# Two-layer modulated transformer with three attention branches and a feed-forward stage

A Trainium2 kernel in Tile, and a series of changes to it. Each change is traced through the code, then its result is given.

The kernel runs two layers over 512 tokens. Each layer has modulated norms, three attention branches (`gla`, `da_attn`, `na_attn`), gates and a squared-ReLU feed-forward, and layer 1 stores only the first 256 columns. The weights given to `plan_w` arrive by DMA into `raw` tiles and are split into high and low F32R parts, so that TensorE forms each of their products from three matmuls in PSUM tags `s` and `g`; VectorE, ScalarE and GpSimd do the elementwise work. Most SBUF tiles come from one tag `u` with 61 slots. Python generators emit the instructions: `drive` chooses among them with the time estimates of `Plan`, and `done` keys hold a generator back until another has emitted what it reads. Tile adds the semaphores and gives each tile its slot at its first write.

## The inputs

The reference program's inputs, by name, type and shape:

~~~text
x: float32 [1, 256, 1024]
c: float32 [1, 1024]
ctx: float32 [1, 256, 1024]
c_ctx: float32 [1024]
w_mod: float32 [2, 1024, 6144]
b_mod: float32 [2, 6144]
norm1_g: float32 [2, 1024]
norm2_g: float32 [2, 1024]
w_in: float32 [2, 1024, 7712]
da_qn_g: float32 [2, 64]
da_kn_g: float32 [2, 64]
da_lambda: float32 [2, 4, 64]
da_subln_g: float32 [2, 128]
gla_a2: float32 [2, 2, 16, 256]
gla_a_b: float32 [2, 2, 256]
gla_gn_g: float32 [2, 128]
na_qn_g: float32 [2, 64]
na_kn_g: float32 [2, 64]
na_rpb: float32 [2, 8, 15, 31]
w_br_da: float32 [2, 512, 1024]
w_br_gla: float32 [2, 512, 1024]
w_br_na: float32 [2, 512, 1024]
w_out: float32 [2, 1024, 1024]
w_ff1: float32 [2, 1024, 4096]
w_ff2: float32 [2, 4096, 1024]
~~~

## The kernel

This version passes the check below. Parts that the changes do not touch are left out, as marked.

~~~python
import math
from contextlib import ExitStack
import numpy as np
import concourse.bacc as bacc
import concourse.bass as bass
import concourse.tile as tile
from concourse import bass_utils, mybir
from concourse.masks import make_identity
F32 = mybir.dt.float32
F32R = mybir.dt.float32r
I32 = mybir.dt.int32
U8 = mybir.dt.uint8
AF = mybir.ActivationFunctionType
ALU = mybir.AluOpType
AX = mybir.AxisListType
P = 128
D = 1024
KT = D // P
T = 256
NTOK = 512
DEPTH = 2
HD = 64
NH8 = 8
FF = 4 * D
EPS = 1e-6
GRID_W = 64
NA_KC = 16
NA_KR = 8
OFF_DQ, OFF_DK, OFF_DV = 0, 512, 1024
OFF_GQ, OFF_GV, OFF_GG, OFF_GA = 1536, 2048, 2560, 3072
OFF_NQ, OFF_NK, OFF_NV = 3104, 3616, 4128
OFF_GATE = (4640, 5664, 6688)
RS = -1.0 / 8192.0
SA_BMOD, SA_N1, SA_N2, SA_W = 0, 48, 56, 64
SB_GQ, SB_GQP, SB_GK, SB_GKP = 0, 64, 128, 192
SB_LAM = 256
SB_SUB, SB_GN, SB_NQ, SB_NK, SB_W = 512, 513, 514, 515, 516
INF = 1e9
NU, NRAW, NW, NWM = 61, 5, 5, 4
HO, HF, HL = 3, 4, 3
TAGS, BANKS = "gs", (4, 4)
DA_K, NA_K = 4, 6
ACT_BIAS, NORM_LATE = 0.3, (5.0, 2.0, 2.0, 5.0)
HOLD = 0
STAT_PAD = 0.0
FW = -1
REFINE = False
AHEAD = 2
MORE = 0, 3
LATE_MORE = (INF, 2, 2, 2, 2, 2)
HLTAG, HLD = "ssgggg", 3
HFTAG = "sggg"
MQS = 1
MOD_LATE = (1.0, 1.0)
SPLIT_LATE = (INF, 1.5, 0.5, 0.0, 0.0, 0.0)
MOD1_AFTER = (0, "ff1", 0)
FIXED = {"DVE": 0.068, "ACT": 0.1, "Pool": 0.045, "PE": 0.002}
PER = {"DVE": 1.04e-3, "ACT": 0.833e-3, "Pool": 2.3e-3, "PE": 1 / 2400}
LATENCY = {"DVE": 0.13, "ACT": 0.2, "Pool": 0.13, "PE": 0.25, "DMA": 2.0}
DMA_PER_BYTE = 2.9 / 2 ** 20
class Plan:
    def __init__(self):
        self.now = dict.fromkeys(("PE", "DVE", "ACT", "Pool", "DMA"), 0.0)
        self.wr, self.rd = {}, {}
    def ready(self, aps):
        return max((self.wr.get(x.tensor.name, 0.0) for x in aps), default=0.0)
    def touched(self, name):
        return max(self.wr.get(name, 0.0), self.rd.get(name, 0.0))
    def note(self, lane, op, args, kw):
        aps = [x for x in args[1:] if isinstance(x, bass.AP)]
        aps += [v for k, v in kw.items() if isinstance(v, bass.AP) and k != "accum_out"]
        out = args[0]
        width = lambda x: math.prod(x.shape[1:])
        n = width(out)
        if op == "dma_start":
            us = n * out.shape[0] * 4 * DMA_PER_BYTE
            self.now["DMA"] = max(self.now["DMA"], self.now["PE"]) + us
            self.wr[out.tensor.name] = max(self.now["DMA"], self.rd.get(out.tensor.name, 0.0) + us) + LATENCY["DMA"]
            return
        if lane == "PE":
            passes = 2 if op == "transpose" else 1 if aps[0].dtype == F32R else 4
            us = max(n, 64) * passes * PER["PE"] * out.shape[0] * aps[0].shape[0] / P ** 2 + FIXED["PE"]
        else:
            n = max(n, max((width(x) for x in aps), default=0))
            sb = lane == "DVE" and op in ("tensor_copy", "tensor_scalar", "memset") and \
                not any(x.tensor.name.startswith("ps") for x in aps)
            us = FIXED[lane] + n * PER[lane] * (0.5 if sb else 1)
            pointers = sum(width(x) == 1 for x in aps) if n > 1 else 0
            if lane == "ACT" and REFINE:
                us += 0.09 * (pointers + ("accum_out" in kw)) - (0.042 if aps[0].tensor.name.startswith("ps") else 0)
            elif lane == "ACT" and "accum_out" in kw:
                us += 0.09
            elif lane == "DVE" and REFINE and pointers:
                us += 0.06
        start = max(self.now[lane], self.ready(aps), self.rd.get(out.tensor.name, 0.0))
        end = start + us
        self.now[lane] = end
# ... lines 98 to 101 left out
class Lane:
    def __init__(self, plan, name, engine):
        self.plan, self.name, self.engine = plan, name, engine
    def __getattr__(self, op):
        f = getattr(self.engine, op)
        def call(*args, **kw):
            r = f(*args, **kw)
            self.plan.note(self.name, op, args, kw)
            return r
        return call
class Task:
    def __init__(self, gen):
        self.gen = gen
        self.need = lambda: 0.0
    def step(self):
        self.need = next(self.gen, None)
        return self.need is not None
def build(nc, tc, ctx, a):
    pl = Plan()
    V, S, G, PE = [Lane(pl, n, e) for n, e in (("DVE", nc.vector), ("ACT", nc.scalar), ("Pool", nc.gpsimd), ("PE", nc.tensor))]
    SP = Lane(pl, "DMA", nc.sync)
    MQ = SP if MQS else G
    now = pl.now
    MULT, ADD, SUB = ALU.mult, ALU.add, ALU.subtract
    ALL = [0, 1, 2, 3]
    uid = [0]
    def nm(s):
        uid[0] += 1
        return f"{s}_{uid[0]}"
    ctx.enter_context(tc.manual_schedule())
    cpool = ctx.enter_context(tc.tile_pool(name="cpool", bufs=1))
    pool = ctx.enter_context(tc.tile_pool(name="pool", bufs=1))
    ppool = ctx.enter_context(tc.tile_pool(name="ppool", bufs=1, space=bass.MemoryType.PSUM))
    def const(name, shape, dtype=F32):
        return cpool.tile(shape, dtype, name=name, tag=name)
    def u(name, dtype=F32):
        return pool.tile([P, 512], dtype, name=nm(name), tag="u", bufs=NU)
    def small(name, shape, bufs=2):
        return pool.tile(list(shape), F32, name=nm(name), tag=f"sm_{name}", bufs=bufs)
    PS = dict(zip(TAGS, BANKS))
    ring = {}
    def turn(t, tag, bufs):
        r = ring.setdefault(tag, [])
        if len(r) == bufs:
            pl.rd[t.tensor.name] = pl.touched(r.pop(0))
        r.append(t.tensor.name)
        return t
    def psum(tag):
        tag = tag if tag in PS else "s"
        return turn(ppool.tile([P, 512], F32, name=nm("ps" + tag), tag=tag, bufs=PS[tag]), tag, PS[tag])
    def buf(name, tag, width, bufs, dtype=F32):
        return turn(pool.tile([P, width], dtype, name=nm(name), tag=tag, bufs=bufs), tag, bufs)
    def need(*aps, ps=None, n=1, lane=None, late=1.0):
        def f():
            t = pl.ready(aps)
            if ps:
                tag = ps if ps in PS else "s"
                i = n - 1 - (PS[tag] - len(ring.get(tag, ())))
                if i >= 0:
                    t = max(t, pl.touched(ring[tag][i]))
            if lane:
                t = max(t, now[lane] - late)
            return t
        return f
    def after(key):
        return lambda: 0.0 if key in done else INF
    def mm(out, lhsT, rhs, start, stop):
        PE.matmul(out, lhsT, rhs, start=start, stop=stop)
    def act_first(act, dve, *ins):
        r = pl.ready(ins)
        return max(now["ACT"], r) + act <= max(now["DVE"], r) + dve + ACT_BIAS
    def copy(out, x, scale=None):
        n = math.prod(out.shape[1:])
        fast = 1 if x.tensor.name.startswith("ps") else 0.5
        if act_first(0.1 + n * PER["ACT"], 0.07 + fast * n * PER["DVE"], x):
            S.activation(out, x, AF.Copy, scale=1.0 if scale is None else scale)
        elif scale is None:
            V.tensor_copy(out, x)
        else:
            V.tensor_scalar(out, x, scale, None, MULT)
    def square(out, x):
        n = math.prod(out.shape[1:])
        if act_first(0.1 + n * PER["ACT"], 0.07 + n * PER["DVE"], x):
            S.activation(out, x, AF.Square)
        else:
            V.tensor_tensor(out, x, x, MULT)
    def rsqrt(dst, x, tmp):
        V.tensor_scalar(dst.bitcast(I32), x.bitcast(I32), -0.5, 1597463007.0, MULT, ADD)
        n = x.shape[-1]
        for thr in (3.0, 12.0, 768.0):
            if n <= 2:
                for i in range(n):
                    c = slice(i, i + 1)
                    V.scalar_tensor_tensor(tmp[:, c], dst[:, c], dst[:, c], x[:, c], MULT, MULT)
            else:
                V.tensor_tensor(tmp, dst, dst, MULT)
                V.tensor_tensor(tmp, tmp, x, MULT)
            V.scalar_tensor_tensor(dst, tmp, -thr, dst, ADD, MULT)
    plan = []
    st = {"load": 0, "split": 0, "cur": 0, "more": 0, "raw": 0, "room": 0, "hold": 0}
    raws, parts, held = {}, {}, []
    def plan_w(src, width=2048):
        plan.extend(src[:, i:i + 1024] for i in range(0, width, 1024))
    def load_weights():
        while st["load"] < len(plan) and st["raw"] < st["room"]:
            r = buf("raw", "raw", 1024, NRAW)
            SP.dma_start(r, plan[st["load"]])
            raws[st["load"]] = r
            st["load"] += 1
            st["raw"] += 1
    def split_weights(force=False):
        n = st["split"]
        if n == len(plan) or len(held) == NW + st["more"]:
            return False
# ... lines 216 to 223 left out
        held.append(held.count(False) == NW)
        cs = [slice(i * 512, (i + 1) * 512) for i in range(2)]
        if held[-1]:
            w = []
            for c in cs:
                w.append((u("xw", dtype=F32R), u("xw", dtype=F32R)))
                S.activation(w[-1][0], s[:, c], AF.Copy)
                V.tensor_tensor(w[-1][1], s[:, c], w[-1][0].bitcast(F32), SUB)
        else:
            h, lo = [buf(t, t, 1024, NW, F32R) for t in ("wh", "wl")]
            S.activation(h, s, AF.Copy)
            V.tensor_tensor(lo, s, h.bitcast(F32), SUB)
            w = [(h[:, c], lo[:, c]) for c in cs]
        parts[n] = (w[0][0], w[1][0], w[0][1], w[1][1])
        st["raw"] -= 1
        st["split"] += 1
        return True
    def refill():
        load_weights()
        while split_weights():
            load_weights()
    def piece():
        if st["split"] > st["cur"]:
            return 0.0
        load_weights()
        return pl.ready([raws[st["cur"]]]) if st["cur"] in raws else INF
    def take():
        while st["split"] <= st["cur"]:
            load_weights()
            assert split_weights(True)
        st["cur"] += 1
        return parts.pop(st["cur"] - 1)
    def retire():
        del held[0]
    jobs, done = [], set()
    def stream():
        while jobs:
            key, barrier, fn = jobs.pop(0)
            if barrier:
                yield after(barrier)
            yield from fn()
            done.add(key)
    def drive(tasks):
        tasks = [Task(t) for t in tasks]
        while True:
            refill()
            best = None
# ... lines 271 to 286 left out
    def rotate(gens, k):
        gens, live = iter(gens), []
        while True:
            while len(live) < k:
                g = next(gens, None)
# ... lines 292 to 294 left out
                if t.step():
                    live.append(t)
            if not live:
                return
            yield lambda: min(t.need() for t in live)
            t = min(live, key=lambda t: t.need())
            if not t.step():
                live.remove(t)
    ident = const("ident", [P, P])
    make_identity(nc, ident)
    ones = const("ones", [P, P])
    V.memset(ones, 1.0)
    rope = const("rope", [P, 2, 2, HD])
    tri = const("tri", [P, 4, P])
    ind = const("ind", [P, P])
    msk = const("msk", [P, 2, 4, P], U8)
    cc = const("cc", [P, KT, 2])
    sc = u("sc").rearrange("p (k n) -> p k n", n=32)[:, :KT]
    sa = [const(f"sa{l}", [P, SA_W]) for l in range(DEPTH)]
    mod = [[const(f"mod{l}{g}", [P, KT, 2]) if l or g > 1 else None for g in range(6)] for l in range(DEPTH)]
    m01 = const("m01", [P, KT, 2, 2])
    mod[0][0], mod[0][1] = m01[:, :, 0], m01[:, :, 1]
    scl = [[const(f"scl{l}{n}", [P, KT, 2]) for n in range(2)] for l in range(DEPTH)]
    def mod_scale(l, n, k0, k1):
        s = scl[l][n][:, k0:k1]
        g = sa[l][:, (SA_N1 if n == 0 else SA_N2) + k0:][:, 0:k1 - k0].unsqueeze(2).to_broadcast([P, k1 - k0, 2])
        V.scalar_tensor_tensor(s, mod[l][1 + 3 * n][:, k0:k1], 1.0, g, ADD, MULT)
    def mods_task():
        for l in range(DEPTH):
            yield after("consts" if l == 0 else MOD1_AFTER)
            groups = ((2, 4, 3, 5), range(6))[l]
            acc = {g: small("macc", [P, 2, KT, 2], 6) for g in groups}
            for ih in ((0,), (1,)) if l == 0 else ((0, 1),):
                cb = {}
                th = {}
                for i in ih:
                    for s in range(2):
                        cb[i, s], th[i, s] = u("cb"), u("cbt")
                        S.dma_start(cb[i, s], a["cr"][s, i].partition_broadcast(P))
                yield need(*cb.values(), lane="ACT")
                for k, c in cb.items():
                    S.activation(th[k], c, AF.Tanh, scale=0.5)
                    V.tensor_scalar(th[k], th[k], 0.5, 0.5, MULT, ADD)
                    G.tensor_tensor(c, c, th[k], MULT)
                todo = [(g, k, i) for g in groups for k in range(KT) for i in ih]
                loaded = []
                def load():
                    if todo:
                        g, k, i = todo.pop(0)
                        loaded.append((g, k, i, buf("wm", "wm", 512, NWM)))
                        MQ.dma_start(loaded[-1][3], a["w_mod"][l, g * KT + k, i])
                for _ in range(NWM):
                    load()
                while loaded:
                    g, k, i, w = loaded.pop(0)
                    for s in range(2):
                        yield need(w, cb[i, s], lane="DVE", late=MOD_LATE[l])
                        V.scalar_tensor_tensor(u("dump") if s == 0 else w, w, 1.0, cb[i, s], MULT, MULT,
                                               accum_out=acc[g][:, i, k, s:s + 1])
                    load()
                    if k == KT - 1 and i == 1:
                        yield need(acc[g], lane="DVE")
                        m = mod[l][g]
                        V.tensor_tensor(m, acc[g][:, 0], acc[g][:, 1], ADD)
                        b = sa[l][:, SA_BMOD + g * KT:SA_BMOD + (g + 1) * KT].unsqueeze(2).to_broadcast([P, KT, 2])
                        V.tensor_tensor(m, m, b, ADD)
                        if g in (1, 4):
                            mod_scale(l, g // 4, 0, KT)
                        done.add(("mod", l, g))
    def norm_stat(acc, k, xk, c):
        if k in (0, KT - 1):
            if len(acc) < (1 if k == 0 else 2):
                acc.append(u("sq"))
            S.activation(acc[-1][:, c], xk[:, c], AF.Square)
        else:
            sq = u("sq")
            S.activation(sq[:, c], xk[:, c], AF.Square)
            V.tensor_tensor(acc[0][:, c], acc[0][:, c], sq[:, c], ADD)
    def norm_sum(ps, acc, i, n, c0, c1):
        nt = (c1 - c0) // P
        for t in range(nt):
            mm(ps[:, t * P:(t + 1) * P], acc[:, c0 + t * P:c0 + (t + 1) * P], ones, i == 0 and t == 0,
               i == n - 1 and t == nt - 1)
    def norm_rms(ps, nt):
        ms = small("ms", [P, 4])
        V.tensor_scalar(ms[:, :nt], ps.rearrange("p (t c) -> p t c", c=P)[:, :nt, 0], 1.0 / D, EPS, MULT, ADD)
        r = small("nr", [P, 4])
        tmp = small("nt", [P, 4])
        rsqrt(r[:, :nt], ms[:, :nt], tmp[:, :nt])
        rb = u("rb").rearrange("p (t c) -> p t c", c=P)
        V.tensor_copy(rb[:, :nt], r[:, :nt].unsqueeze(2).to_broadcast([P, nt, P]))
        return rb
    def norm_bcast(rb, nt, tag):
        pb = psum(tag)
        for t in range(nt):
            mm(pb[:, t * P:(t + 1) * P], rb[:, t, :], ident, True, True)
        return pb
    def split_pair(name, ncol):
        if ncol <= 256:
            t = u(name, dtype=F32R)
            return t[:, :ncol], t[:, 256:256 + ncol]
        return u(name, dtype=F32R), u(name, dtype=F32R)
    def split(z, pair=None):
        h, lo = pair or split_pair("sp", z.shape[-1])
        copy(h, z)
        V.tensor_tensor(lo, z, h.bitcast(F32), SUB)
        return h, lo
    def norm_apply(l, n, x, pb, c0, c1, ncol, h, i, ready=lambda k: 0.0):
        parts_ = [(s, slice(max(c0, s * T), min(c1, (s + 1) * T))) for s in range(2) if max(c0, s * T) < min(c1, (s + 1) * T)]
        def first(k):
            y = u("hn")
            for s, c in parts_:
                V.scalar_tensor_tensor(y[:, c], x[k][:, c], scl[l][n][:, k, s:s + 1], pb[:, c.start - c0:c.stop - c0],
                                       MULT, MULT)
                S.activation(h[k][0][:, c], y[:, c], AF.Identity, bias=mod[l][3 * n][:, k, s:s + 1])
            return y
        last = None
        for k in range(KT + 1):
            y = None
            if k < KT:
                if len(h) == k:
                    h.append(split_pair("h", ncol))
                f = need(pb, x[k], lane="DVE", late=NORM_LATE[2 * l + n])
                yield lambda: max(f(), ready(k))
                y = first(k)
            if last is not None:
                hh, hl = h[k - 1]
                for s, c in parts_:
                    V.scalar_tensor_tensor(hl[:, c], last[:, c], mod[l][3 * n][:, k - 1, s:s + 1], hh[:, c].bitcast(F32),
                                           ADD, SUB)
                for j in i:
                    done.add((l, "h", n, k - 1, j))
            last = y
    def norm_task(l, n, x, acc, h, i, key, c0, c1, ncol, bcast=None):
        yield after(key)
        yield after(("mod", l, 3 * n))
# ... lines 431 to 445 left out
    def h_need(l, n, k, i, hk, *aps, **kw):
        f = need(*aps, **kw)
        return lambda: max(f(), pl.ready(hk[k])) if (l, "h", n, k, i) in done else INF
# ... lines 449 to 477 left out
    def chan_mm(ps, w, kk, rhs, c, first, last, to=None):
        wh, wl = [x[:, kk % 4 * P:(kk % 4 + 1) * P] for x in w[kk // 4::2]]
        rh, rl = [x[:, c] for x in rhs]
        o = ps[:, to or c]
        mm(o, wh, rh, first, False)
        mm(o, wh, rl, False, False)
        mm(o, wl, rh, False, last)
# ... lines 485 to 498 left out
    def scale_heads(out, z, r, width):
        g = 512 // width
        V.tensor_tensor(out.rearrange("p (g w) -> p g w", w=width), z.rearrange("p (g w) -> p g w", w=width),
                        r.unsqueeze(2).to_broadcast([P, g, width]), MULT)
    def to_y_tile(src, t0, j, gain, y):
        yield need(*src, ps="t")
        ps = psum("t")
        for s in range(2):
            PE.transpose(ps[:, s * P:(s + 1) * P], src[s][:, j * P:(j + 1) * P], ident)
        yh, yl = [x[:, t0 * P:(t0 + 2) * P] for x in y[j]]
        S.activation(yh, ps[:, :T], AF.Copy, scale=gain)
        V.scalar_tensor_tensor(yl, ps[:, :T], gain, yh.bitcast(F32), MULT, SUB)
# ... lines 511 to 523 left out
    def transpose_4(x):
        ps = psum("t")
        for i in range(4):
            PE.transpose(ps[:, i * P:(i + 1) * P], x[:, i * P:(i + 1) * P], ident)
        return ps
    def kq_heads(j, q, k, kgain, out):
# ... lines 530 to 543 left out
        done.add((id(out), j))
    def scores(pss, kq, t, k0, k1):
        c = slice(t * P, (t + 1) * P)
        kh, kl, qh, ql = kq
        for n, (x, y) in enumerate(((qh, kh), (qh, kl), (ql, kh))):
            for i, ps in enumerate(pss):
                r = slice(64 * i, 64 * i + 64)
                PE.matmul(ps, x[r, c], y[r, k0:k1], start=n == 0, stop=n == 2, tile_position=(64 * i, 0))
    def heads_units(q, k, kgain, lat, ctx, finish_):
        kq = {}
        order = [kq_heads(0, q, k, kgain, kq)]
        for j in range(4):
            if j < 3:
                order.append(kq_heads(j + 1, q, k, kgain, kq))
            left = [len(lat + ctx)]
            order += [counted(unit(j, kq, *w), left) for unit, *w in lat + ctx]
            order.append(finish_(j, left))
        return order
    def counted(g, left):
        yield from g
        left[0] -= 1
    def all_done(left):
        return lambda: INF if left[0] else 0.0
    def kq_need(kq, j, **kw):
        return lambda: need(*kq[j], **kw)() if len(kq.get(j, ())) == 4 else INF
# ... lines 569 to 612 left out
        def weigh(e, st_, c, sl_):
            s1, s2 = sl_
            V.reciprocal(st_[:, 4 + s1:5 + s1], st_[:, s1:s1 + 1])
            V.reciprocal(st_[:, 4 + s2:5 + s2], st_[:, s2:s2 + 1])
            cf = small("dcf", [P, 1], 8)
            V.scalar_tensor_tensor(cf, st_[:, 4 + s2:5 + s2], nlam, st_[:, s1:s1 + 1], MULT, MULT)
            V.scalar_tensor_tensor(e[0][:, c], e[1][:, c], cf, e[0][:, c], MULT, ADD)
# ... lines 620 to 682 left out
    def na_attn(L, y):
# ... lines 684 to 698 left out
        def bias(j):
            tbs[j] = []
            for i in range(2):
                b = u("tb")[:, :384]
                SP.dma_start(b, a["natb"][l, 2 * j + i])
                tbs[j].append(b)
        bias(0)
        def pv(po, pt, c0, m, v_, start, stop):
            for c in range(2):
                PE.matmul(po[64 * c:64 * c + 64], pt[:, c0 + 64 * c:c0 + 64 * c + 64], v_, start=start, stop=stop,
                          tile_position=(0, 64 * c))
# ... lines 710 to 739 left out
        def ctx_unit(j, kq):
# ... lines 741 to 746 left out
            es = [u("ne"), u("ne")]
            for i, ps in enumerate(pss):
                V.tensor_reduce(mx[:, 2 * i:2 * i + 2], ps.rearrange("p (t k) -> p t k", t=2), AX.X, ALU.max, negate=True)
                for t in range(2):
                    S.activation(es[i][:, t * T:(t + 1) * T], ps[:, t * T:(t + 1) * T], AF.Exp,
# ... lines 752 to 754 left out
            for e in es:
                yield need(e, ps="t")
                pts.append(u("pt"))
                copy(pts[-1], transpose_4(e))
            yield need(*pts, ps="o")
            po = psum("o")
            for t in range(2):
                for i, pt in enumerate(pts):
                    for m in range(2):
                        pv(po[:, t * P + i * HD:t * P + (i + 1) * HD], pt, (2 * t + m) * P, m,
# ... lines 765 to 767 left out
            for t in range(2):
                V.tensor_tensor(o[2 + t][:, 2 * j * HD:2 * (j + 1) * HD].rearrange("p (i d) -> p i d", i=2),
                                po[:, t * P:(t + 1) * P].rearrange("p (i d) -> p i d", i=2),
                                rc[:, 2 * t:2 * t + 2].unsqueeze(2).to_broadcast([P, 2, HD]), MULT)
        def pair_end(j, left):
            yield all_done(left)
            for t in range(0, nq, 2):
                yield from to_y_tile(o[t:t + 2], t, j, 0.5, y)
# ... lines 776 to 778 left out
    def gla(L, y):
        l, need_ctx, qk, v, sg = L["l"], L["need_ctx"], L["qk"], L["gv"], L["sg"]
        yield after((l, "ga"))
        gat, sb = L["gat"], L["sb"]
        ab, a2 = L["gl"]
        gain = small("ggain", [P, 1], 1)
        V.tensor_scalar(gain, sb[:, SB_GN:SB_GN + 1], 0.25 * RS, None, MULT)
        la, lt = [u("la") for _ in range(4)], [u("lt") for _ in range(4)]
        for t in range(4):
            yield need(gat, a2, ps="s")
            ps = psum("s")
            mm(ps, gat[:, t * P:(t + 1) * P], a2, True, True)
            V.tensor_tensor(la[t], ps, ab, ADD)
            V.scalar_tensor_tensor(lt[t], la[t], -1.0, la[t], MULT, ALU.min)
            S.activation(lt[t], lt[t], AF.Exp)
        yield need(*lt, lane="ACT")
        for t in (2, 3, 0, 1):
            S.activation(lt[t], lt[t], AF.Ln, bias=1.0)
        for t in (2, 3, 0, 1):
            V.scalar_tensor_tensor(la[t], la[t], 0.0, lt[t], ALU.min, SUB)
        yield after((l, "gv"))
        am0 = [u("amask") for _ in range(2)]
        for t in am0:
            G.memset(t, 0.0)
        hrd = lambda x: x.rearrange("p (h r d) -> p h r d", h=4, r=2)
        bc = lambda x: x.rearrange("p (h d) -> p h d", h=4).unsqueeze(2).to_broadcast([P, 4, 2, HD])
        state = [u("S"), None, None, u("S")]
        G.memset(state[0][0:64, :], 0.0)
        G.memset(state[3][64:128, :], 0.0)
        for stage in range(2):
            tl = (2, 3) if stage == 0 else (0, 1)
            outs = stage == 1 or need_ctx
            qeT, at, ds, dec = [None] * 2, [None] * 2, [None] * 2, [None] * 2
            def tile_steps(b, t):
                lat = la[t]
                yield need(lat, ps="s")
                pr = psum("s")
                for r in range(2):
                    mm(hrd(pr)[:, :, r], tri[:, 2 + r, :], hrd(lat)[:, :, r], True, True)
                kd = u("kd")
                S.activation(kd, pr, AF.Exp)
                V.tensor_tensor(hrd(kd), hrd(kd), bc(qk[t][:, 256:512]), MULT)
                yield need(lat, ps="t")
                pd = psum("t")
                for h in range(4):
                    mm(pd[:, h * P:(h + 1) * P], lat[:, h * P:(h + 1) * P], ind, True, True)
                dc = small("dec", [P, 4, 2], 4)
                S.activation(dc, pd.rearrange("p (h c r) -> p h c r", h=4, c=2)[:, :, :, 0], AF.Exp)
                dec[b] = dc
                if outs:
                    yield need(lat, ps="s")
                    pc = psum("s")
                    for r in range(2):
                        mm(hrd(pc)[:, :, r], tri[:, r, :], hrd(lat)[:, :, r], True, True)
                    qe = u("qe")
                    S.activation(qe, pc, AF.Exp)
                    ke = u("ke")
                    S.activation(ke, pc, AF.Exp, scale=-1.0)
                    V.tensor_tensor(hrd(qe), hrd(qe), bc(qk[t][:, 0:256]), MULT)
                    V.tensor_tensor(hrd(ke), hrd(ke), bc(qk[t][:, 256:512]), MULT)
                ds[b] = []
                yield need(kd, ps="s", n=2)
                px = [psum("s"), psum("s")]
                for h in range(4):
                    for c in range(2):
                        rows = slice(64 * c, 64 * c + 64)
                        PE.matmul(px[c][:, h * P:(h + 1) * P], kd[rows, h * P:(h + 1) * P],
                                  v[t][rows, h * P:(h + 1) * P], start=True, stop=True, tile_position=(64 * c, 0))
                for c in range(2):
                    ds[b].append(u("ds"))
                    copy(ds[b][c], px[c])
                if not outs:
                    return
                yield need(ke, ps="t")
                keT = u("keT")
                copy(keT, transpose_4(ke))
                yield need(qe, ps="t")
                qT = u("qeT")
                copy(qT, transpose_4(qe), HD ** -0.5)
                qeT[b] = qT
                yield need(keT, qT, ps="s", n=2)
                px = [psum("s"), psum("s")]
                for h in range(4):
                    for r in range(2):
                        rows = slice(64 * r, 64 * r + 64)
                        PE.matmul(px[r][:, h * P:(h + 1) * P], keT[rows, h * P:(h + 1) * P],
                                  qT[rows, h * P:(h + 1) * P], start=True, stop=True, tile_position=(64 * r, 0))
                for r in range(2):
                    V.copy_predicated(am0[r], msk[:, r].rearrange("p h c -> p (h c)"), px[r])
                am = u("am")
                V.tensor_tensor(am, am0[0], am0[1], ADD)
                at[b] = am
            yield from rotate([tile_steps(b, t) for b, t in enumerate(tl)], 2)
            nxt = [None] * 4
            state[1], state[2] = u("S"), u("S")
            if stage == 0:
                nxt[0], nxt[3] = u("S"), u("S")
            for s in range(4):
                yield need(*[d for b in ds for d in b], lane="DVE")
                for r in range(2):
                    c = s if r == 0 else 3 - s
                    if s == 3:
                        if stage == 1:
                            continue
                        dst = nxt[0 if r == 0 else 3]
                    else:
# ... lines 885 to 891 left out
            if outs:
                os = []
                for b, t in enumerate(tl):
                    yield need(at[b], v[t], *state, ps="o")
                    po = psum("o")
                    for h in range(4):
                        mm(po[:, h * P:(h + 1) * P], at[b][:, h * P:(h + 1) * P], v[t][:, h * P:(h + 1) * P], h == 0, False)
                    for h in range(4):
                        for c in range(2):
# ... lines 901 to 904 left out
                    o = u("go")
                    copy(o, po)
                    os.append(o)
                r = yield from heads_rms(os, P)
                yield after((l, "gg"))
                for b, t in enumerate(tl):
                    yield need(os[b], r, sg[t], lane="DVE")
                    scale_heads(os[b], os[b], r[:, b], P)
# ... lines 913 to 916 left out
    def start(l, h):
# ... lines 918 to 922 left out
        L = dict(l=l, h=h, ncol=ncol, qt=qt, need_ctx=need_ctx, m=[None] * KT, mh=[None] * KT)
        def copy_to(lst, cols=None):
            def f(i, ps):
                z = u("z")
                c0, c1 = cols[i][1:] if cols else (0, 512)
                copy(z[:, c0:c1], ps[:, c0:c1])
                lst.append(z)
            return f
        def group(name, g, ts):
            L[name] = []
            tok_job(l, (l, name), wt(g), h, full(ts), copy_to(L[name]))
        p = [(t, 0, 512) if t in qt else (t, 256, 512) for t in ALL]
        L["qk"] = []
        tok_job(l, (l, "qk"), wt(3), h, p, copy_to(L["qk"], p), first=l > 0)
        plan_w(a["w_ga"][l], 1024)
        def ga():
            L["sb"] = pool.tile([P, SB_W], F32, name=nm("sb"), tag="sb", bufs=1)
            SP.dma_start(L["sb"], a["sb"][l])
            ab, a2 = u("gl"), u("gl")
            for i, t in enumerate((ab, a2)):
                SP.dma_start(t, a["gl"][l, i])
            a2s = u("a2", dtype=F32R)[0:96]
            L["gl"] = ab, a2s
            yield piece
            w = take()
            yield need(*w, ps="g")
            ps = psum("g")
            for k in range(KT):
                yield need(*w)
                chan_mm(ps, w, k, h[k], slice(0, NTOK), k == 0, k == KT - 1)
            retire()
            gat = u("gat", dtype=F32R)[0:96]
            copy(gat, ps[0:96])
            V.tensor_tensor(gat[32:64], ps[32:64], gat[32:64].bitcast(F32), SUB)
            copy(a2s, a2[0:96])
            V.tensor_tensor(a2s[64:96], a2[64:96], a2s[64:96].bitcast(F32), SUB)
            L["gat"] = gat
        jobs.append(((l, "ga"), None, ga))
        L["sg"] = []
        def gate_evac(i, ps):
            t1 = u("sgt")
            S.activation(t1, ps, AF.Tanh, scale=0.5)
            z = u("sg")
            V.scalar_tensor_tensor(z, t1, 1.0, ps, ADD, MULT)
            L["sg"].append(z)
        group("gv", 4, ALL)
        tok_job(l, (l, "gg"), wt(5), h, full(qt), gate_evac)
        for name, g, ts in (("dq", 0, qt), ("dk", 1, ALL), ("dv", 2, ALL)):
            group(name, g, ts)
        cols = slice(0, ncol)
        L["gt"] = {}
        group_ = 1 if need_ctx else 2
        slots = [slice(i * ncol, (i + 1) * ncol) for i in range(group_)]
        def gate_pair(gi, j0):
            plan_w(a["w_gate"][l, gi, j0 // 2])
            def run():
                for j in (j0, j0 + 1):
# ... lines 980 to 982 left out
                    for k in range(KT):
                        first = i == k == 0
                        yield need(*w, ps="g" if first else None)
                        if first:
                            ps = psum("g")
                        chan_mm(ps, w, k, h[k], cols, first, i == group_ - 1 and k == KT - 1, slots[i])
                    retire()
                    if i == group_ - 1:
# ... lines 991 to 1024 left out
        def merge(bi, gi, name, ahead=False):
            for j0 in range(0, KT, 2):
                gate_pair(gi, j0)
                if not ahead:
                    br_pair(bi, gi, name, j0)
            if ahead:
                for j0 in range(0, KT, 2):
                    br_pair(bi, gi, name, j0)
# ... lines 1033 to 1038 left out
    def more(n):
        st["more"] = n
        yield lambda: 0.0
    def branches(L):
        l, ncol = L["l"], L["ncol"]
        lam_init = 0.8 - 0.6 * math.exp(-0.3 * l)
        for name, f in (("y_gla", lambda y: gla(L, y)), ("y_da", lambda y: da_attn(L, lam_init, y)),
                        ("y_na", lambda y: na_attn(L, y))):
            yield after((l, {"y_gla": "qk", "y_da": "gg", "y_na": "dv"}[name]))
            if name == "y_na":
                yield after(("mod", l, 5 if l == 0 else 2))
            L[name] = [split_pair("y", ncol) for _ in range(4)]
            yield from f(L[name])
            done.add((l, name))
    def finish(L, x, h2):
        l, ncol, mh = L["l"], L["ncol"], L["mh"]
        last = l == DEPTH - 1
        NQ = 1 if last else 4
        MT = FF // P // NQ
# ... lines 1058 to 1060 left out
        def residual(ps, k, g, c):
            for s in range(2):
                b0, b1 = max(c.start, s * T), min(c.stop, (s + 1) * T)
                if b0 < b1:
                    V.scalar_tensor_tensor(x[k][:, b0:b1], ps[:, b0:b1], mod[l][g][:, k, s:s + 1], x[k][:, b0:b1], MULT, ADD)
# ... lines 1066 to 1102 left out
        def bcast(pb):
            rbc.append(u("rbc"))
            copy(rbc[0][:, :T], pb[:, :T])
            done.add((l, "rbc"))
# ... lines 1107 to 1126 left out
        def act(m, ps, c):
            r1 = u("r1")[:, :c.stop - c.start]
            S.activation(r1, ps[:, c], AF.Relu)
            square(r1, r1)
            if m not in res["act"]:
                res["act"][m] = split_pair("act", ncol)
            split(r1, [p[:, c] for p in res["act"][m]])
        def ahead():
            yield need(rbc[0])
            for _ in range(AHEAD):
                if st["split"] in raws:
                    split_weights(True)
# ... lines 1139 to 1208 left out
            def ff2_tile(ps, j, c, qq=qq):
                residual(ps, j, 5, c)
                if qq == NQ - 1:
                    if last:
                        SP.dma_start(a["out"][j], x[j][:, :T])
                    else:
                        norm_stat(res["acc2"], j, x[j], c)
# ... lines 1216 to 1221 left out
    def load_x(eng):
        t = []
        for k in range(KT):
            t.append(u("x"))
            eng.dma_start(t[k], a["xc"][k])
        return t
    def load_x_job():
        x.extend(load_x(G))
        yield lambda: 0.0
    x0 = []
    acc0 = []
    def begin():
# ... lines 1234 to 1238 left out
        def load(k):
            ts = []
            for i in range(4):
                t = u("wm0")
                SP.dma_start(t, a["w_mod0"][k][:, i * 512:(i + 1) * 512])
                ts.append(t.rearrange("p (k n) -> p k n", k=2))
            return ts
# ... lines 1246 to 1257 left out
        for l in range(DEPTH):
            V.tensor_scalar(sa[l][:, SA_N1:SA_N1 + 2 * KT], sa[l][:, SA_N1:SA_N1 + 2 * KT], RS, None, MULT)
        st["hold"] += 1
        for k in range(KT):
# ... lines 1262 to 1264 left out
            if k in (1, 3, 5):
                V.tensor_tensor(acc0[-1], acc0[-1], sq, ADD)
            else:
                acc0.append(sq)
            if k in (1, 3, 5, 6, 7):
                done.add(("stat", len(acc0) - 1))
        def part(k):
# ... lines 1272 to 1282 left out
            for g in range(2):
                PE.transpose(ps2[:, g * P:(g + 1) * P], ev[:, g * P:(g + 1) * P], ident)
            V.tensor_reduce(m01[:, k], ps2[:, :2 * P].rearrange("p (j g r) -> p j r g", j=2, g=4)[:, :, 0:2, :], AX.X, ADD)
            b = sa[0][:, SA_BMOD:SA_BMOD + 2 * KT].rearrange("p (j k) -> p k j", j=2)[:, k]
            V.tensor_tensor(m01[:, k], m01[:, k], b.unsqueeze(2).to_broadcast([P, 2, 2]), ADD)
            mod_scale(0, 0, k, k + 1)
            done.add(("m01", k))
        yield from rotate([part(k) for k in range(KT)], 2)
    def first_norm():
        for i in range(5):
            yield after(("stat", i))
            yield need(acc0[i], ps="s" if i == 0 else None)
            if i == 0:
                ps = psum("s")
            norm_sum(ps, acc0[i], i, 5, 0, NTOK)
        rb = norm_rms(ps, 4)
        yield need(rb, ps="o")
        pb = norm_bcast(rb, 4, "o")
        def ready(k):
            if k == 2:
                st["hold"] = 0
            return after(("m01", k))()
        yield from norm_apply(0, 0, x0, pb, 0, NTOK, NTOK, h, [0, 1], ready)
        for dst, n in ((tri, "tri"), (ind, "ind"), (rope, "rope")):
            S.dma_start(dst, a[n])
        mskf = u("mskf")[:, :2 * P].rearrange("p (r c) -> p r c", r=2)
        S.dma_start(mskf, a["msk"].rearrange("p (r c) -> p r c", r=2))
        for r in range(2):
            V.tensor_copy(msk[:, r], mskf[:, r].unsqueeze(1).to_broadcast([P, 4, P]))
        done.add("consts")
    h, h1, x = [], [], []
    h2 = [[], []]
    L0 = start(0, h)
    res = finish(L0, x, h2[0])
    L1 = start(1, h1)
    x1 = []
    res1 = finish(L1, x1, h2[1])
    def norms(i):
        c = (i * T, (i + 1) * T)
        yield from norm_task(0, 1, x, lambda: res["acc"], h2[0], [i], (0, "out", 1, i), *c, NTOK)
        yield from norm_task(1, 0, x, lambda: res["acc2"], h1, [i], (0, "ff2", 3, 6, i), *c, NTOK)
        if i == 0:
            yield after((1, "gv"))
            for k in range(0, KT, 2):
                yield need(lane="DVE")
                t = u("x1")
                for j in range(2):
                    copy(t[:, j * T:j * T + T], x[k + j][:, :T])
                    x1.append(t[:, j * T:j * T + T])
            yield from norm_task(1, 1, x1, lambda: res1["acc"], h2[1], [0, 1], (1, "out", 1), 0, T, T, res1["bcast"])
    def attention():
        yield from branches(L0)
        yield from branches(L1)
    drive([first_norm(), begin(), norms(0), norms(1), attention(), mods_task(), stream()])
def _consts():
# ... lines 1338 to 1343 left out
    cb = np.concatenate([-np.sin(ar), np.sin(ar), -np.sin(ac), np.sin(ac)], 1)
    rope = np.stack([ca, cb]).astype(np.float32).reshape(2, 2, P, HD).transpose(2, 0, 1, 3)
    s, t = np.arange(P)[:, None], np.arange(P)[None, :]
    same = (s // 64) == (t // 64)
    tri = np.stack([same & (s <= t), same & (s >= t), same & (s > t), same & (s < t)], 1).astype(np.float32) / 16.0
    ind = np.where(same, np.float32(1.0 / 16), np.float32(0.0))
    m2 = np.stack([same & (s <= t), same & (s >= t)], 1).astype(np.float32)
    return dict(rope=np.ascontiguousarray(rope), tri=np.ascontiguousarray(tri), ind=ind, msk=m2.reshape(P, 2 * P))
def _layout(i):
    c = np.ascontiguousarray
# ... lines 1354 to 1363 left out
    def tok(off):
        w = w_in[:, :, off:off + 512].reshape(DEPTH, 2, 4, P, 512)
        return w.transpose(0, 1, 3, 2, 4).reshape(DEPTH, 2, P, 2048)
# ... lines 1367 to 1417 left out
def kernel(**inputs):
# ... lines 1419 to 1422 left out
    for n, v in arrs.items():
        a[n] = nc.dram_tensor(n, v.shape, mybir.dt.from_np(v.dtype), kind="ExternalInput").ap()
    a["out"] = nc.dram_tensor("out", (KT, P, T), F32, kind="ExternalOutput").ap()
# ... lines 1426 to 1432 left out
~~~

## The check

Each version is built for the chip and then run in the instruction-level simulator with its race detector on. The run must end, and the outputs must be finite and agree with the reference within bounds. A version can fail by a data race (a PSUM bank conflict among them), a semaphore race, a deadlock, NaN or inf, wrong values, a read of memory that it has not written, or a refusal by the build. The simulator fills memory that was never written with NaN and refuses most reads of bytes that still belong to an earlier tile. Tile gives a tile its slot at its first write; tiles of one tag take their slots in the order in which the code first writes them, while other ready work may be reordered; a deadlock over slots is found when the kernel is built.

## Change 1, to the kernel above

This one passes the check and is taken as given; a later change starts from it.

~~~diff
--- before.py
+++ after.py
@@ -305,7 +305,7 @@
     ones = const("ones", [P, P])
     V.memset(ones, 1.0)
     rope = const("rope", [P, 2, 2, HD])
-    tri = const("tri", [P, 4, P])
+    tri = const("tri", [P, 4, P], F32R)
     ind = const("ind", [P, P])
     msk = const("msk", [P, 2, 4, P], U8)
     cc = const("cc", [P, KT, 2])
@@ -315,10 +315,10 @@
     m01 = const("m01", [P, KT, 2, 2])
     mod[0][0], mod[0][1] = m01[:, :, 0], m01[:, :, 1]
     scl = [[const(f"scl{l}{n}", [P, KT, 2]) for n in range(2)] for l in range(DEPTH)]
-    def mod_scale(l, n, k0, k1):
-        s = scl[l][n][:, k0:k1]
-        g = sa[l][:, (SA_N1 if n == 0 else SA_N2) + k0:][:, 0:k1 - k0].unsqueeze(2).to_broadcast([P, k1 - k0, 2])
-        V.scalar_tensor_tensor(s, mod[l][1 + 3 * n][:, k0:k1], 1.0, g, ADD, MULT)
+    def mod_scale(l, n, k0, k1, ns=2):
+        s = scl[l][n][:, k0:k1, :ns]
+        g = sa[l][:, (SA_N1 if n == 0 else SA_N2) + k0:][:, 0:k1 - k0].unsqueeze(2).to_broadcast([P, k1 - k0, ns])
+        V.scalar_tensor_tensor(s, mod[l][1 + 3 * n][:, k0:k1, :ns], 1.0, g, ADD, MULT)
     def mods_task():
         for l in range(DEPTH):
             yield after("consts" if l == 0 else MOD1_AFTER)
@@ -354,12 +354,13 @@
                     load()
                     if k == KT - 1 and i == 1:
                         yield need(acc[g], lane="DVE")
-                        m = mod[l][g]
-                        V.tensor_tensor(m, acc[g][:, 0], acc[g][:, 1], ADD)
-                        b = sa[l][:, SA_BMOD + g * KT:SA_BMOD + (g + 1) * KT].unsqueeze(2).to_broadcast([P, KT, 2])
+                        ns = 1 if l == DEPTH - 1 and g > 1 else 2
+                        m = mod[l][g][:, :, :ns]
+                        V.tensor_tensor(m, acc[g][:, 0, :, :ns], acc[g][:, 1, :, :ns], ADD)
+                        b = sa[l][:, SA_BMOD + g * KT:SA_BMOD + (g + 1) * KT].unsqueeze(2).to_broadcast([P, KT, ns])
                         V.tensor_tensor(m, m, b, ADD)
                         if g in (1, 4):
-                            mod_scale(l, g // 4, 0, KT)
+                            mod_scale(l, g // 4, 0, KT, ns)
                         done.add(("mod", l, g))
     def norm_stat(acc, k, xk, c):
         if k in (0, KT - 1):
@@ -794,8 +795,11 @@
         yield need(*lt, lane="ACT")
         for t in (2, 3, 0, 1):
             S.activation(lt[t], lt[t], AF.Ln, bias=1.0)
+        las = [None] * 4
         for t in (2, 3, 0, 1):
             V.scalar_tensor_tensor(la[t], la[t], 0.0, lt[t], ALU.min, SUB)
+        for t in (2, 3, 0, 1):
+            las[t] = split(la[t])
         yield after((l, "gv"))
         am0 = [u("amask") for _ in range(2)]
         for t in am0:
@@ -809,12 +813,16 @@
             tl = (2, 3) if stage == 0 else (0, 1)
             outs = stage == 1 or need_ctx
             qeT, at, ds, dec = [None] * 2, [None] * 2, [None] * 2, [None] * 2
+            def sums(i, t):
+                ps = psum("s")
+                for r in range(2):
+                    for j, x in enumerate(las[t]):
+                        mm(hrd(ps)[:, :, r], tri[:, i + r, :], hrd(x)[:, :, r], j == 0, j == 1)
+                return ps
             def tile_steps(b, t):
                 lat = la[t]
-                yield need(lat, ps="s")
-                pr = psum("s")
-                for r in range(2):
-                    mm(hrd(pr)[:, :, r], tri[:, 2 + r, :], hrd(lat)[:, :, r], True, True)
+                yield need(*las[t], ps="s")
+                pr = sums(2, t)
                 kd = u("kd")
                 S.activation(kd, pr, AF.Exp)
                 V.tensor_tensor(hrd(kd), hrd(kd), bc(qk[t][:, 256:512]), MULT)
@@ -826,10 +834,8 @@
                 S.activation(dc, pd.rearrange("p (h c r) -> p h c r", h=4, c=2)[:, :, :, 0], AF.Exp)
                 dec[b] = dc
                 if outs:
-                    yield need(lat, ps="s")
-                    pc = psum("s")
-                    for r in range(2):
-                        mm(hrd(pc)[:, :, r], tri[:, r, :], hrd(lat)[:, :, r], True, True)
+                    yield need(*las[t], ps="s")
+                    pc = sums(0, t)
                     qe = u("qe")
                     S.activation(qe, pc, AF.Exp)
                     ke = u("ke")
@@ -943,6 +949,9 @@
                 SP.dma_start(t, a["gl"][l, i])
             a2s = u("a2", dtype=F32R)[0:96]
             L["gl"] = ab, a2s
+            yield need(a2)
+            copy(a2s, a2[0:96])
+            V.tensor_tensor(a2s[64:96], a2[64:96], a2s[64:96].bitcast(F32), SUB)
             yield piece
             w = take()
             yield need(*w, ps="g")
@@ -954,8 +963,6 @@
             gat = u("gat", dtype=F32R)[0:96]
             copy(gat, ps[0:96])
             V.tensor_tensor(gat[32:64], ps[32:64], gat[32:64].bitcast(F32), SUB)
-            copy(a2s, a2[0:96])
-            V.tensor_tensor(a2s[64:96], a2[64:96], a2s[64:96].bitcast(F32), SUB)
             L["gat"] = gat
         jobs.append(((l, "ga"), None, ga))
         L["sg"] = []
@@ -1303,8 +1310,11 @@
                 st["hold"] = 0
             return after(("m01", k))()
         yield from norm_apply(0, 0, x0, pb, 0, NTOK, NTOK, h, [0, 1], ready)
-        for dst, n in ((tri, "tri"), (ind, "ind"), (rope, "rope")):
+        for dst, n in ((ind, "ind"), (rope, "rope")):
             S.dma_start(dst, a[n])
+        trif = u("trif").rearrange("p (r c) -> p r c", r=4)
+        S.dma_start(trif, a["tri"])
+        V.tensor_copy(tri, trif)
         mskf = u("mskf")[:, :2 * P].rearrange("p (r c) -> p r c", r=2)
         S.dma_start(mskf, a["msk"].rearrange("p (r c) -> p r c", r=2))
         for r in range(2):
~~~

## Change 2, to the kernel above

This one passes the check and is taken as given; a later change starts from it.

~~~diff
--- before.py
+++ after.py
@@ -30,7 +30,7 @@
 OFF_GQ, OFF_GV, OFF_GG, OFF_GA = 1536, 2048, 2560, 3072
 OFF_NQ, OFF_NK, OFF_NV = 3104, 3616, 4128
 OFF_GATE = (4640, 5664, 6688)
-RS = -1.0 / 8192.0
+RS = 1.0
 SA_BMOD, SA_N1, SA_N2, SA_W = 0, 48, 56, 64
 SB_GQ, SB_GQP, SB_GK, SB_GKP = 0, 64, 128, 192
 SB_LAM = 256
@@ -82,6 +82,8 @@
             us = max(n, 64) * passes * PER["PE"] * out.shape[0] * aps[0].shape[0] / P ** 2 + FIXED["PE"]
         else:
             n = max(n, max((width(x) for x in aps), default=0))
+            if ALU.pow in args:
+                n = 200 + 30 * n
             sb = lane == "DVE" and op in ("tensor_copy", "tensor_scalar", "memset") and \
                 not any(x.tensor.name.startswith("ps") for x in aps)
             us = FIXED[lane] + n * PER[lane] * (0.5 if sb else 1)
@@ -185,18 +187,8 @@
             S.activation(out, x, AF.Square)
         else:
             V.tensor_tensor(out, x, x, MULT)
-    def rsqrt(dst, x, tmp):
-        V.tensor_scalar(dst.bitcast(I32), x.bitcast(I32), -0.5, 1597463007.0, MULT, ADD)
-        n = x.shape[-1]
-        for thr in (3.0, 12.0, 768.0):
-            if n <= 2:
-                for i in range(n):
-                    c = slice(i, i + 1)
-                    V.scalar_tensor_tensor(tmp[:, c], dst[:, c], dst[:, c], x[:, c], MULT, MULT)
-            else:
-                V.tensor_tensor(tmp, dst, dst, MULT)
-                V.tensor_tensor(tmp, tmp, x, MULT)
-            V.scalar_tensor_tensor(dst, tmp, -thr, dst, ADD, MULT)
+    def rsqrt(dst, x, tmp=None):
+        G.tensor_tensor(dst, x, nhalf[:, :x.shape[-1]], ALU.pow)
     plan = []
     st = {"load": 0, "split": 0, "cur": 0, "more": 0, "raw": 0, "room": 0, "hold": 0}
     raws, parts, held = {}, {}, []
@@ -304,6 +296,8 @@
     make_identity(nc, ident)
     ones = const("ones", [P, P])
     V.memset(ones, 1.0)
+    nhalf = const("nhalf", [P, 32])
+    V.memset(nhalf, -0.5)
     rope = const("rope", [P, 2, 2, HD])
     tri = const("tri", [P, 4, P])
     ind = const("ind", [P, P])
~~~

## Change 3, to the kernel above

~~~diff
--- before.py
+++ after.py
@@ -348,6 +348,8 @@
                 while loaded:
                     g, k, i, w = loaded.pop(0)
                     for s in range(2):
+                        if l == DEPTH - 1 and s == 1 and g > 1:
+                            continue
                         yield need(w, cb[i, s], lane="DVE", late=MOD_LATE[l])
                         V.scalar_tensor_tensor(u("dump") if s == 0 else w, w, 1.0, cb[i, s], MULT, MULT,
                                                accum_out=acc[g][:, i, k, s:s + 1])
~~~

The change skips, in the last layer's modulation for g above 1, the `s == 1` product that writes column 1 of `acc[g]`. Two things are to be checked: whether every element of `acc[g]` that the `V.tensor_tensor` into `m` reads has been written, and whether no later instruction uses column 1 of `mod[1][g]` or `scl[1][1]`.

`acc[g]` is `small("macc", [P, 2, KT, 2], 6)`: 32 elements per partition, indexed by i, k and s. Its only writer is `accum_out=acc[g][:, i, k, s:s + 1]`, one element per call. In layer 1 the groups 0 and 1 still get all 32. From g = 2 on, `continue` drops the 16 calls with `s == 1`. At k = 7, i = 1, `V.tensor_tensor(m, acc[g][:, 0], acc[g][:, 1], ADD)` still reads both columns of both halves, so 16 of the elements it reads were not written through this tile.

The tag has 6 slots. Layer 0 uses four tiles and layer 1's g = 0 and g = 1 two more, so the tile for g = 2 is the seventh and takes over a slot of layer 0. Its column-1 bytes still belong to that earlier tile, and the simulator refuses the read.

Layer 1 uses those `mod` and `scl` tiles only with `s == 0`: `norm_apply` covers 0 to `T` and `x1` is 256 wide. A chip would merely carry stale numbers in an unused column; only the simulator's rule is broken.

Verdict: it reads memory that it has not written, or goes out of bounds.

Result: the version read memory that it had not written, or went out of bounds.

~~~text
RuntimeError: Attempt to read data for sbuf tensor macc_1336_6286 (id: 1056) accessed memory that's potentially conflicting with
  - macc_126_551 (line 140, 
~~~

## Change 4, on top of change 1

~~~diff
--- before.py
+++ after.py
@@ -348,6 +348,8 @@
                 while loaded:
                     g, k, i, w = loaded.pop(0)
                     for s in range(2):
+                        if l == DEPTH - 1 and s == 1 and g > 1:
+                            continue
                         yield need(w, cb[i, s], lane="DVE", late=MOD_LATE[l])
                         V.scalar_tensor_tensor(u("dump") if s == 0 else w, w, 1.0, cb[i, s], MULT, MULT,
                                                accum_out=acc[g][:, i, k, s:s + 1])
~~~

The change skips, in the last layer's modulation for g above 1, the `s == 1` product that writes column 1 of `acc[g]`. Two things are to be checked: whether the `ns` slices of `acc[g]`, `m` and `mod_scale` touch only columns that are written, and whether `norm_apply` and `residual` use only `s == 0` of those `mod[1][g]` tiles.

The skip tests `l == DEPTH - 1 and s == 1 and g > 1`, and in the version it starts from `ns` is 1 under the same l and g. For such a group the calls with `s == 0` write `acc[g][:, i, k, 0:1]` for two i and eight k, which is 16 elements. `todo` lists k = 7, i = 1 last in its group, so all 16 precede the sum. The sum reads `acc[g][:, 0, :, :ns]` and `acc[g][:, 1, :, :ns]`, exactly those 16. `m` is `mod[l][g][:, :, :ns]`, the bias is broadcast to `[P, KT, ns]`, and for g = 4 `mod_scale` reads and writes `:ns`. Groups 0 and 1 skip nothing and keep `ns` 2.

Layer 1's second norm covers 0 to `T`, so `parts_` in `norm_apply` holds only `s == 0`; for `s == 1` the test is 256 < 256. `residual` meets `s == 1` only for columns from 256 up, while `x1[k]` has 256 columns. The norm that does use both columns, n = 0, reads `mod[1][0]` and `scl[1][0]`, which stay complete.

Verdict: it passes the check.

Result: the version passed the check.

## Change 5, on top of change 2

~~~diff
--- before.py
+++ after.py
@@ -30,7 +30,7 @@
 OFF_GQ, OFF_GV, OFF_GG, OFF_GA = 1536, 2048, 2560, 3072
 OFF_NQ, OFF_NK, OFF_NV = 3104, 3616, 4128
 OFF_GATE = (4640, 5664, 6688)
-RS = 1.0
+RS = -1.0 / 8192.0
 SA_BMOD, SA_N1, SA_N2, SA_W = 0, 48, 56, 64
 SB_GQ, SB_GQP, SB_GK, SB_GKP = 0, 64, 128, 192
 SB_LAM = 256
~~~

The change sets `RS` back to -1/8192 and leaves `rsqrt` as the single power by `nhalf`. Two things are to be checked: whether `RS` is the reciprocal of the factor that `rsqrt` leaves on its result, and whether `gain` in `gla`, which is `0.25 * RS` times the stored weight, brings the `heads_rms` result to its true scale.

In the version it starts from, `rsqrt` is `G.tensor_tensor(dst, x, nhalf[:, :x.shape[-1]], ALU.pow)`, and `nhalf` holds -0.5. The result is x to the power -1/2 with a factor of 1. `RS` is now -1/8192, the reciprocal of -8192, a factor that nothing leaves any more.

`norm_rms` passes its result on unscaled, and `norm_bcast` multiplies it by `ident`. The norm weights, 16 columns from `SA_N1` that hold both norms of a layer, are multiplied by `RS`, and `mod_scale` carries that into `scl`. So `y` in `norm_apply` is -1/8192 of its true value, while the shift `mod[l][3 * n]` is added at full size. Every `h` is then almost the shift alone.

In `gla`, `gain` is the stored weight times `0.25 * RS`, and `scale_heads` has applied a true reciprocal root, so the branch's output is also scaled by -1/8192. All of these numbers are finite. They pass through the projections and the feed-forward into `residual`, and `SP.dma_start(a["out"][j], x[j][:, :T])` stores values far from the reference.

Verdict: it gives wrong values.

Result: the version gave wrong values.

~~~text
output 0 (1, 256, 1024): relative error 9.987e-01 (under 2e-2 is asked for); farthest at (0, 95, 262): 0.11844758689403534 for 246.09326171875
~~~

## Change 6, to the kernel above

This one passes the check and is taken as given; a later change starts from it.

~~~diff
--- before.py
+++ after.py
@@ -82,6 +82,8 @@
             us = max(n, 64) * passes * PER["PE"] * out.shape[0] * aps[0].shape[0] / P ** 2 + FIXED["PE"]
         else:
             n = max(n, max((width(x) for x in aps), default=0))
+            if ALU.pow in args:
+                n = 100 + 4 * n
             sb = lane == "DVE" and op in ("tensor_copy", "tensor_scalar", "memset") and \
                 not any(x.tensor.name.startswith("ps") for x in aps)
             us = FIXED[lane] + n * PER[lane] * (0.5 if sb else 1)
@@ -304,6 +306,8 @@
     make_identity(nc, ident)
     ones = const("ones", [P, P])
     V.memset(ones, 1.0)
+    nhalf = const("nhalf", [P, 32])
+    V.memset(nhalf, -0.5)
     rope = const("rope", [P, 2, 2, HD])
     tri = const("tri", [P, 4, P])
     ind = const("ind", [P, P])
~~~

## Change 7, on top of change 6

This one passes the check and is taken as given; later changes start from it.

~~~diff
--- before.py
+++ after.py
@@ -82,8 +82,6 @@
             us = max(n, 64) * passes * PER["PE"] * out.shape[0] * aps[0].shape[0] / P ** 2 + FIXED["PE"]
         else:
             n = max(n, max((width(x) for x in aps), default=0))
-            if ALU.pow in args:
-                n = 100 + 4 * n
             sb = lane == "DVE" and op in ("tensor_copy", "tensor_scalar", "memset") and \
                 not any(x.tensor.name.startswith("ps") for x in aps)
             us = FIXED[lane] + n * PER[lane] * (0.5 if sb else 1)
~~~

## Change 8, on top of change 7

~~~diff
--- before.py
+++ after.py
@@ -30,7 +30,7 @@
 OFF_GQ, OFF_GV, OFF_GG, OFF_GA = 1536, 2048, 2560, 3072
 OFF_NQ, OFF_NK, OFF_NV = 3104, 3616, 4128
 OFF_GATE = (4640, 5664, 6688)
-RS = -1.0 / 8192.0
+RS = 1.0
 SA_BMOD, SA_N1, SA_N2, SA_W = 0, 48, 56, 64
 SB_GQ, SB_GQP, SB_GK, SB_GKP = 0, 64, 128, 192
 SB_LAM = 256
@@ -82,6 +82,8 @@
             us = max(n, 64) * passes * PER["PE"] * out.shape[0] * aps[0].shape[0] / P ** 2 + FIXED["PE"]
         else:
             n = max(n, max((width(x) for x in aps), default=0))
+            if ALU.pow in args:
+                n = 200 + 30 * n
             sb = lane == "DVE" and op in ("tensor_copy", "tensor_scalar", "memset") and \
                 not any(x.tensor.name.startswith("ps") for x in aps)
             us = FIXED[lane] + n * PER[lane] * (0.5 if sb else 1)
~~~

The change sets `RS` to 1.0 and adds a price for `ALU.pow` operations to `Plan.note`, while `rsqrt` keeps its three iterations. Two things are to be checked: whether `ALU.pow in args` evaluates to a plain truth value for every recorded call, and whether `RS` is the reciprocal of the factor that the three passes of `rsqrt` leave in `dst`.

`args` is a Python tuple of tiles, numbers and operation names. `rsqrt` passes `MULT` and `ADD`, and no printed call passes `ALU.pow`, so the new branch prices none of them.

Each pass of `rsqrt` computes (y²x - thr)·y. With thr 3.0 it leaves -2 times the Newton step; with 12.0 the factor becomes 16; with 768.0 it becomes -8192. `RS` is 1.0, so the norm weights no longer cancel it, and `norm_apply` yields `h` as -8192 times the normalised value plus the shift.

`gat` and the gate logits in `gla` are linear in `h`. `la` is their log-sigmoid, and for a negative logit it is about the logit itself. `pc` sums `la`/16 inclusively within a block of 64 tokens. `kd` and `qe` take the exponential of sums that are at most zero and stay finite. `S.activation(ke, pc, AF.Exp, scale=-1.0)` takes the opposite sign: fp32 overflows above 88.7, a sum of 1419 in -`la`, or 0.173 in unscaled logits. Almost every position passes that within a few tokens, and reading this `s` bank gives inf.

Verdict: it produces NaN or inf.

Result: the version produced NaN or inf.

~~~text
NonfiniteError: dt.float32@pss_218_914_set:[[512, 128], [1, 512]]_acted has 64528 nonfinite elements, 98.4619140625%
~~~
